# A change to a kernel

A Trainium2 kernel in raw Bass. Each change is traced through the code before it is run; then its result is given, and at the end why.

## The inputs

From the reference program:

~~~python
D_MODEL = 1024
BATCH = 1
SEQ = 256
DEPTH = 2
HEAD_DIM = 64
A_HEADS = 4
IDX_HEADS = 8
IDX_DIM = 64
DSA_TOPK_MAX = 256
DSA_IDX_SCALE = (IDX_HEADS ** -0.5) * (IDX_DIM ** -0.5)
B_HEADS = 4
MOBA_BLOCK = 256
MOBA_TOPK = 3
MOBA_Q_CHUNK = 64
C_HEADS = 8
Q_BLOCK = 128
D_FF = 2816
ROPE_THETA = 10000.0
RMS_EPS = 1e-6
A_WIDTH = A_HEADS * HEAD_DIM
B_WIDTH = B_HEADS * HEAD_DIM
C_WIDTH = C_HEADS * HEAD_DIM
MIX_WIDTH = A_WIDTH + B_WIDTH + C_WIDTH
IN_SIZES = (A_WIDTH, HEAD_DIM, HEAD_DIM, IDX_HEADS * IDX_DIM, IDX_DIM, IDX_HEADS,
            B_WIDTH, B_WIDTH, B_WIDTH,
            C_WIDTH, C_WIDTH, C_WIDTH, C_HEADS, C_WIDTH)
IN_WIDTH = sum(IN_SIZES)
CTX_LEN = 256
GRID_W = 64
N_EVEN = (DEPTH + 1) // 2
N_ODD = DEPTH // 2
EPS = 1e-6
ML_HEADS = 4
ML_DQK = 128
ML_DV = 128
ML_CHUNK = 64
ML_QK_W = ML_HEADS * ML_DQK
ML_W = ML_HEADS * ML_DV
ML_GATES = 4 * ML_HEADS
GLA_HEADS = 4
GLA_DK = 64
GLA_DV = 128
GLA_LR = 16
GLA_TAU = 16.0
GLA_CHUNK = 32
RW_HEAD = 64
def setup_inputs(seed=0):
    out = dict(first_inputs(seed))
    for name, value in second_inputs(seed + 1).items():
        if name != "x":
            out[name + "_2"] = value
    return out
def setup_inputs(seed=0):
    import zlib
    import numpy as np
    out = dict(_drawn_inputs(seed))
    spreads = {}
    factors = {'a_q_norm': 5.354,
     'a_k_norm': 4.771,
     'b_q_norm': 5.813,
     'b_k_norm': 6.247,
     'c_q_norm': 5.351,
     'c_k_norm': 4.983,
     'norm_g_2': 3.111,
     'ffn_conv_b_2': 8.0,
     'ev_conv_b_2': 200.0,
     'ev_gla_b_2': 5.902,
     'ev_head_g_2': 113.06,
     'rw_w1_2': 176.774,
     'rw_w2_2': 172.854,
     'rw_a0_2': 5.859,
     'rw_a1_2': 5.848,
     'rw_a2_2': 5.867,
     'rw_w0_2': 3.816}
    for name, (base, spread) in spreads.items():
        noise = np.random.default_rng([zlib.crc32(name.encode()), seed]).standard_normal(out[name].shape)
        drawn = base * np.exp(spread * noise) if base else spread * noise
        out[name] = jnp.asarray(drawn.astype(out[name].dtype))
    for name, factor in factors.items():
        out[name] = (out[name] * factor).astype(out[name].dtype)
    return out
~~~

## The kernel

This version passes the check below. Parts that the changes do not touch are left out, as marked.

~~~python
from contextlib import ExitStack
from collections import namedtuple
import numpy as np
import concourse.bass as bass
from concourse import mybir
F32 = mybir.dt.float32
F32R = mybir.dt.float32r
ALU = mybir.AluOpType
ACT = mybir.ActivationFunctionType
AX = mybir.AxisListType
E05 = float(np.exp(np.float64(-0.5)))
WS = 2048
# ... lines 13 to 23 left out
        for n, key in enumerate(keys):
# ... lines 25 to 42 left out
        self.eng, self.step, self.steps, self.before = eng, step, 0, None
# ... lines 44 to 54 left out
class Vector(Line):
    def tt(self, o, a, b, op, then=None):
        self.turn()
        self.done(self.eng.tensor_tensor(o, a, b, op), then)
    def tsc(self, o, a, s1, s2, op0, op1, then=None):
# ... lines 60 to 64 left out
    def stt(self, o, a, s, b, op0, op1, then=None):
        self.turn()
        self.done(self.eng.scalar_tensor_tensor(out=o, in0=a, scalar=s, in1=b, op0=op0, op1=op1), then)
    def copy(self, o, i, then=None):
        self.turn()
        self.done(self.eng.tensor_copy(o, i), then)
    def red(self, o, i, op, then=None):
        self.turn()
        self.done(self.eng.tensor_reduce(o, i, AX.X, op), then)
    def peak(self, o, i, then=None):
        self.turn()
        self.done(self.eng.tensor_reduce(o, i, AX.X, ALU.max, negate=True), then)
    def recip(self, o, i, then=None):
        self.turn()
        self.done(self.eng.reciprocal(o, i), then)
    def fill(self, o, v, then=None):
        self.turn()
        self.done(self.eng.memset(o, v), then)
    def top8(self, o, i, then=None):
        self.turn()
        self.done(self.eng.max(o, i), then)
    def drop8(self, o, m8, i, v, then=None):
        self.turn()
        self.done(self.eng.match_replace(o, m8, i, v), then)
    def scan(self, o, a, b, init, op0, op1, then=None):
# ... lines 90 to 92 left out
    def act(self, o, i, f, then=None, bias=0.0, scale=1.0, total=None):
        self.turn()
        if total is None:
            self.done(self.eng.activation(o, i, f, bias=bias, scale=scale), then)
        else:
            self.done(self.eng.activation(o, i, f, bias=bias, scale=scale, accum_out=total), then)
    def copy(self, o, i, then=None, scale=1.0):
        self.turn()
        self.done(self.eng.activation(o, i, ACT.Copy, scale=scale), then)
class Pool(Line):
    def tt(self, o, a, b, op, then=None):
# ... lines 104 to 107 left out
        self.eng, self.taken = eng, [()] * 8
    def bank(self, b, *taken_by):
        for tick in self.taken[b]:
            self.eng.wait_ge(*tick)
        self.taken[b] = taken_by
# ... lines 113 to 116 left out
    def mm(self, o, l, r, a, z, then=None):
        ins = self.eng.matmul(o, l, r, start=a, stop=z)
        if then is not None:
            ins.then_inc(*then.of.next(then.key))
    def tr(self, o, i, ident, then=None):
# ... lines 122 to 129 left out
def tile_plan(dr):
# ... lines 131 to 133 left out
    def ffn_tiles(i, gu, dn, mod=None):
        for f in range(22):
            plan.append((("gu", i, f), gu[f], WS))
        for n in range(2):
            for g in range(6):
                w = 512 * min(4, 22 - 4 * g)
                plan.append((("dn", i, n, g), dn[n, g][:, 0:w], w))
                if mod is not None and n == 0 and g < 2:
# ... lines 142 to 174 left out
    plan.append((("rwo", 0, 0), dr["rwo"][0, 0], WS))
    plan.append((("rg2",), dr["rg2"], 1024))
    for n, g in ((0, 1), (1, 0), (1, 1)):
        plan.append((("rwo", n, g), dr["rwo"][n, g], WS))
# ... lines 179 to 181 left out
HELD_OUT = {("evo", 0, 1): 4, ("evo", 1, 0): 1, ("rw2",): 3, ("rg2",): 3, ("rwo", 0, 0): 4}
# ... lines 183 to 187 left out
BEHIND_HIGH = {("rkv", 2, 1): ("rkv", 0, 2), ("rw2",): ("rkv", 0, 3), ("rwo", 0, 0): ("rw2",)}
AFTER_SCAN = (("rwo", 0, 1), ("rwo", 1, 0), ("rwo", 1, 1))
# ... lines 190 to 192 left out
    return key[0] in SPLIT and not (key[0:2] == ("gu", 5) and key[2] % 2)
def split_runs(keys):
    runs = [[]]
    for key in keys:
        if key[0] in SPLIT:
# ... lines 198 to 206 left out
def program(nc, dr, out):
    ctx = ExitStack()
    with ctx:
# ... lines 210 to 213 left out
        def signal(name, keys):
            return Signal(sem(name), keys)
# ... lines 216 to 218 left out
        psum = ctx.enter_context(nc.psum_tensor("psum", [128, 8, 512], F32))
        def bank(i):
            return psum[:, i, :]
# ... lines 222 to 273 left out
        w_free = signal("w_free", freed)
# ... lines 275 to 277 left out
        for key, _, _ in plan:
# ... lines 279 to 325 left out
        def mms(T, specs, then=None):
            for n, (o, l, r, a, z) in enumerate(specs):
                T.mm(o, l, r, a, z, then if n == len(specs) - 1 else None)
        def trs(T, specs, then=None):
# ... lines 330 to 332 left out
        NORMS = [("f", 0), ("m", 0), ("f", 1), ("f", 2), ("m", 1), ("f", 3), ("e", 1), ("e", 0), ("c", 4, 1),
                 ("c", 4, 0), ("r", 1), ("r", 0), ("c", 5, 0)]
        RAW = (("r", 1), ("r", 0))
        FB, OB = (6, 7, 2, 3), (0, 1, 4, 5)
        RAW_ROWS = ([(RAW[0], k) for k in range(4)]
                    + [(q, k) for n, p in ((0, ()), (2, (4, 5)), (4, (6, 7)))
# ... lines 339 to 348 stand in the diff
        xt_mm = signal("xt_mm", [(q, k) for q in NORMS for k in range(8)])
        xh_ok = signal("xh_ok", [x for q in NORMS if q != RAW[1]
                                 for x in (RAW_ROWS if q == RAW[0] else [(q, k) for k in range(8)])])
        xw_ok = signal("xw_ok", [(q, k) for q in SHARED for k in (0, 2, 4, 6)])
        xl_ok = signal("xl_ok", [(q, k) for q in NORMS if q not in RAW for k in range(8)])
        STAGES = [("f", 0), ("m", 0), ("f", 1), ("f", 2), ("m", 1), ("f", 3)]
        h_ok = signal("h_ok", [(s, n, tb) for s in STAGES for n in range(2) for tb in range(2)])
        GATES = [("e", 1), ("e", 0), ("c", 4, 1), ("c", 4, 0), ("r", 0), ("c", 5, 0)]
        md_ok = signal("md_ok", [(l, i) for l in range(2) for i in range(2)])
        def src_of(q):
            if q[0] == "f":
                g = P("ng")[:, ((q[1] % 2) * 2 + q[1] // 2) * 8:((q[1] % 2) * 2 + q[1] // 2) * 8 + 8]
                return h, (lambda k: g[:, k:k + 1]), None, 0, 256
            if q[0] == "m":
                g = P("ng")[:, (4 + q[1]) * 8:(4 + q[1]) * 8 + 8]
                return h, (lambda k: g[:, k:k + 1]), None, 0, 256
            l = 0 if q in (("e", 0), ("e", 1), ("c", 4, 0), ("c", 4, 1)) else 1
            part, w = (1 if q[0] == "c" else 0), q[-1]
            both = q != ("c", 5, 0)
            return ((hc if w else h), (lambda k: mD[:, 2 * part, k, w:w + 1]),
                    (lambda k: mT[l][:, 3 * part, k, w:w + 1]), 256 if both and not w else 0, 512 if both else 256)
        def scratch_of(q):
            if q in RAW:
                o = 15616 + 256 * q[1]
                return arena[:, o:o + 256].rearrange("p (t j) -> p t j", t=2), arena[:, 16128:16640]
            else:
                o = 14108 if q[0] == "c" else 13312
                x = arena[:, o:o + 3072]
            d = x[:, 256:512] if q == ("c", 4, 0) else x[:, 0:256]
            return d.rearrange("p (t j) -> p t j", t=2), x[:, 2048:2560]
# ... lines 379 to 389 left out
        def nsmall(q):
            return nsm[NORMS.index(q) % 2]
# ... lines 392 to 399 left out
        def rows_ready(q, n, t):
            if q not in SOURCE:
# ... lines 402 to 408 stand in the diff
                return 4 + k % 4
            if q in RAW:
                return FB[k] if k < 4 else OB[k - 4]
            return (0, 1, 4, 5)[k % 4] if q == ("e", 1) else k
        def x_place(q, k):
            return (k + 4) % 8 if q in (("f", 1), ("f", 3)) else k
        def norm_squares(A, q, n, ts=range(2)):
            src = src_of(q)[0]
# ... lines 417 to 431 stand in the diff
                A.eng.wait_ge(*xt_mm[q, k])
                A.act(xh(256)[:, x_place(q, k), :], bank(norm_bank(q, k))[:, 0:256], ACT.Identity, xh_ok((q, k)), scale=scale(k))
        def rows_dve(D, q, ks):
            scale = src_of(q)[1]
            for k in ks:
                o = x_place(q, k)
                D.eng.wait_ge(*xh_ok[q, k])
                D.stt(xl(256)[:, o, :], bank(norm_bank(q, k))[:, 0:256], scale(k), xh(256)[:, o, :].bitcast(F32),
                      ALU.mult, ALU.subtract, xl_ok((q, k)))
        def turn_rows(T, q, ks):
            src = src_of(q)[0]
            for k in ks:
                b = norm_bank(q, k)
                T.bank(b, xl_ok[q, k])
                for t in range(2):
                    if k % 4 == 0:
                        T.eng.wait_ge(*rows_ready(q, k // 4, t))
                    T.mm(bank(b)[:, 128 * t:128 * t + 128], src[:, t, 128 * k:128 * k + 128], ident, True, True,
                         xt_mm((q, k)) if t else None)
        def late_act(A, q):
            norm_squares(A, q, 1)
            rows_act(A, q, range(4, 8))
            norm_root(A, q)
# ... lines 455 to 458 left out
        def late_dve(D, q):
            sm = nsmall(q)
# ... lines 461 to 463 left out
            norm_means(D, q)
            rows_dve(D, q, range(4, 8))
            if q in LATE_GATES:
                D.eng.wait_ge(*rs_ok[q])
                D.tsc(sm[:, 18:20], sm[:, 16:18], 0.5, None, ALU.mult, None, rh_ok(q))
            split_on(split_dve, D, key)
        def row_factors_pe(T, q):
            sm = nsmall(q)
            T.bank(6, rb_ok[q])
            T.eng.wait_ge(*rs_ok[q])
            for t in range(2):
                T.mm(bank(6)[:, 128 * t:128 * t + 128], sm[:, 16 + t:17 + t].to_broadcast([128, 128]), ident, True, True,
                     rb_mm(q) if t else None)
        def row_high(A, q, k):
# ... lines 478 to 484 stand in the diff
                A.act(o, p, ACT.Identity, xh_ok((q, k)), scale=scale(k), bias=shift(k))
            if q in SHARED and k % 2 == 0:
                A.act(whole_of(q, k), p, ACT.Identity, xw_ok((q, k)), scale=scale(k), bias=shift(k))
        def row_low(D, q, k):
            src, scale, shift, c0, cols = src_of(q)
# ... lines 490 to 496 stand in the diff
            elif shift is None:
                D.stt(lo, p, scale(k), hi, ALU.mult, ALU.subtract, xl_ok((q, k)))
            else:
                x = whole_of(q, k) if q == ("c", 5, 0) else ntmp[:, :]
                D.tsc(x, p, scale(k), shift(k), ALU.mult, ALU.add)
                D.tt(lo, x, hi, ALU.subtract, xl_ok((q, k)))
        def norm_act(A, q):
            if q in LATE:
                late_act(A, q)
# ... lines 506 to 512 stand in the diff
                norm_root(A, q)
            if q == FFN1[0]:
                split_act(A, ("gu", 0, 0))
                se.wait_ge(ld_prm, 16)
            if shift is not None:
# ... lines 518 to 520 left out
            if q in LAST:
                split_on(split_act, A, LAST[q])
            if q == FFN1[0]:
# ... lines 524 to 543 stand in the diff
                late_dve(D, q)
# ... lines 545 to 551 stand in the diff
                ve.wait_ge(ld_prm, 16)
            for k in range(8):
# ... lines 554 to 560 left out
        def norm_pe(T, q, ks=range(8)):
            te = T.eng
            src = src_of(q)[0]
            for k in ks:
                b = norm_bank(q, k)
                T.bank(b, xh_ok[q, k] if q in RAW else xl_ok[q, k])
                for t in range(2):
                    if k == 0:
# ... lines 569 to 574 stand in the diff
        silu_ok = signal("silu_ok", [(i, f) for i in range(4) for f in range(22)])
        img_ok = signal("img_ok", [(i, f) for i in (4, 5) for f in range(22)])
# ... lines 577 to 579 left out
        hh_ok = signal("hh_ok", [(i, u) for i in FFNS for u in (["half"] + list(range(12)) if i == 4 else range(22))])
        hl_ok = signal("hl_ok", [(i, u) for i in FFNS for u in (["half"] + list(range(12)) if i == 4 else range(22))])
# ... lines 582 to 600 left out
        def half_products(T, k, cols, b, wt, o, then=None):
# ... lines 602 to 605 left out
        def conv_entry_pe(T):
            tiles = [("gu", 4, f) for f in range(2)]
            def chunk(k, cols):
                for f, key in enumerate(tiles):
                    for half in range(2):
                        b = 2 * f + half
                        if k == 0 and cols == CTX:
                            T.eng.wait_ge(*w_lo[key])
                            T.bank(b, prod_ok[4, f] if half else gate_free(4, f))
                        then = None
                        if k == 7 and cols == LAT:
                            then = w_free(key) if half else gate_mm((4, f))
                        half_products(T, k, cols, b, (high(key), low(key)), 1024 * half + 128 * k, then)
            norm_pe(T, CONV[0], range(4))
            for k in range(8):
                T.eng.wait_ge(*xl_ok[CONV[0], k])
                if k == 7:
                    norm_pe(T, CONV[1], range(4))
                chunk(k, CTX)
                if k < 4:
                    norm_pe(T, CONV[0], (k + 4,))
            for k in range(8):
                T.eng.wait_ge(*xl_ok[CONV[1], k])
                chunk(k, LAT)
                if k < 4:
                    norm_pe(T, CONV[1], (k + 4,))
        def conv_entry_act(A):
            row_high(A, CONV[0], 0)
            gate_squares(A, ("e", 0), 1, (1,))
            row_high(A, CONV[0], 1)
            gate_root(A, ("e", 0))
            for k in (2, 3, 4):
                row_high(A, CONV[0], k)
            norm_squares(A, CONV[1], 0)
            row_high(A, CONV[0], 5)
            norm_squares(A, CONV[1], 1, (0,))
            row_high(A, CONV[0], 6)
            norm_squares(A, CONV[1], 1, (1,))
            norm_root(A, CONV[1])
            row_high(A, CONV[0], 7)
            for k in range(8):
                row_high(A, CONV[1], k)
            split_on(split_act, A, LAST[CONV[1]])
        def conv_entry_dve(D):
            row_low(D, CONV[0], 0)
            gate_factors(D, ("e", 0))
            row_low(D, CONV[0], 1)
            gate_mult(D, ("e", 0), 1, (1,))
            row_low(D, CONV[0], 2)
            gate_add(D, ("e", 0), 0)
            row_low(D, CONV[0], 3)
            gate_add(D, ("e", 0), 1, (0,))
            row_low(D, CONV[0], 4)
            gate_add(D, ("e", 0), 1, (1,))
            row_low(D, CONV[0], 5)
            norm_means(D, CONV[1])
            row_low(D, CONV[0], 6)
            norm_diagonal(D, CONV[1])
            row_low(D, CONV[0], 7)
            for k in range(8):
                row_low(D, CONV[1], k)
            split_on(split_dve, D, LAST[CONV[1]])
# ... lines 668 to 686 left out
        def down_bank(i, n, tb):
            return (2 + 4 * n + tb) % 8 if i == 4 else (6 + tb if n == 0 else 2 + tb)
# ... lines 689 to 697 stand in the diff
            return yd_ok[i, n, tb] if tb % 2 else ya_ok[i, n, tb]
        def ffn_pe(T, i):
            te = T.eng
            tok = 512 if i == 4 else 256
            norms = norms_of(i)
# ... lines 703 to 708 stand in the diff
            x_hi, x_lo = xh(tok), xl(tok)
            def gate_up(f, ks):
# ... lines 711 to 713 left out
                for half in range(2):
                    b = 2 * (f % 3) + half
                    if ks[0] == 0:
                        T.bank(b, up_free(i, f) if half else gate_free(i, f))
                    for k in ks:
                        if f == 0 and half == 0:
                            for q in norms:
                                te.wait_ge(*xl_ok[q, k])
                        o = 1024 * half + 128 * k
                        x = x_place(norms[0], k)
                        then = None if k < 7 else w_free(key) if half else gate_mm((i, f))
# ... lines 725 to 741 left out
            tbs = range(tok // 128)
            for n in range(2):
                for g, blocks_here in down_steps(i, n, tbs):
# ... lines 745 to 747 left out
                    if i == 4:
                        te.wait_ge(*hl_ok[i, m if m else "half"])
                    elif n == 0:
                        te.wait_ge(*hl_ok[i, 4 * g + chunks(g) - 1])
                    for tb in blocks_here:
# ... lines 753 to 755 left out
                        for k in range(chunks(g)):
# ... lines 757 to 764 left out
                            if k == chunks(g) - 1:
                                if tb == tbs[-1]:
                                    then = w_free(key)
                                elif g == 5:
# ... lines 769 to 775 left out
                    if n and g == 0:
# ... lines 777 to 779 left out
                        elif i == 5:
# ... lines 781 to 783 left out
                    elif i == 4 and n == 0 and g == 2:
# ... lines 785 to 808 left out
        def ffn_act(A, i):
# ... lines 810 to 844 left out
            for n in range(2):
                for g in range(6):
                    if i == 4:
# ... lines 848 to 851 left out
                        elif m < 11:
# ... lines 853 to 856 left out
                    if n == 0 and i == 3 and g == 1:
                        norm_begin(A, ("e", 1))
                        norm_squares(A, ("e", 1), 1)
                    if n == 0 and i == 3 and g == 2:
                        norm_root(A, ("e", 1))
# ... lines 862 to 867 left out
                    if n and g == 1:
                        for q in GATED[i]:
                            gate_squares(A, q, 0)
# ... lines 871 to 875 left out
                        mod_act(A, 1, 11)
                if i >= 4:
# ... lines 878 to 884 stand in the diff
                                norm_squares(A, RAW[0], 0)
                                norm_squares(A, RAW[0], 1)
            if i == 4:
                norm_root(A, RAW[0])
                gate_squares(A, GATED[i][1], 1)
        GATED = {i: [] for i in range(4)}
        GATED.update({4: [("c", 4, 1), ("c", 4, 0)], 5: [("c", 5, 0)]})
# ... lines 892 to 903 left out
        def high_opening(A):
            for half in range(2):
                k = slice(2 * half, 2 * half + 2)
                A.eng.wait_ge(*prod_ok[4, 2 * half + 1])
                A.copy(HH4[:, 0, k, :], hT[:, k, :], hh_ok((4, 0) if half else (4, "half")))
        def low_opening(D):
            for half in range(2):
                k = slice(2 * half, 2 * half + 2)
                key = (4, 0) if half else (4, "half")
# ... lines 913 to 923 left out
        def conv_taps(D, i, f):
# ... lines 925 to 929 left out
            for j in range(1, 9):
                r, c = j // 3, j % 3
                D.stt(al, g[:, r:r + 4, c:c + 64], w9[:, l, j, f:f + 1], al, ALU.mult, ALU.add,
                      conv_ok((i, f)) if j == 8 and i == 5 else None)
            if i == 4:
                ac = a[:, 0:256]
                D.tsc(ac, IMC[:, f % 2, 0:256], w9[:, l, 3, f:f + 1], fcb[:, l, f:f + 1], ALU.mult, ALU.add)
                for j in (1, 2):
                    D.stt(ac, IMC[:, f % 2, j:j + 256], w9[:, l, 3 + j, f:f + 1], ac, ALU.mult, ALU.add,
# ... lines 939 to 982 left out
        def ffn_dve(D, i):
# ... lines 984 to 1006 left out
            for n in range(2):
                for g in range(6):
                    if i == 4:
# ... lines 1010 to 1015 left out
                        elif m < 11:
# ... lines 1017 to 1027 left out
                    if n and g == 2:
                        for q in GATED[i]:
                            gate_mult(D, q, 0)
# ... lines 1031 to 1034 left out
                for tb in range(2 if i < 4 else 0):
                    ve.wait_ge(*down_done(i, n, tb))
                    d = h[:, tb, 512 * n:512 * n + 512]
# ... lines 1038 to 1043 stand in the diff
                        gate_factors(D, GATES[2])
                        gate_add(D, GATES[2], 0)
# ... lines 1046 to 1053 stand in the diff
        PP = arena[:, 0:7584].rearrange("p (b n) -> p b n", b=2)
        HT = arena[:, 7584:12704].rearrange("p (a t) -> p a t", a=20)
# ... lines 1056 to 1074 left out
        HEADS = ([("a", i, 4 + i // 2, i % 2, 19, V0) for i in range(4)]
# ... lines 1076 to 1158 left out
        def mixer_pe(T, l):
# ... lines 1160 to 1162 left out
            for n in range(8):
                w = WIN[n]
                for g in TWO:
# ... lines 1166 to 1168 left out
                    for tb in TWO:
# ... lines 1170 to 1173 left out
                        for k in range(4):
                            if n == 0 and tb == 0:
                                te.wait_ge(*xl_ok[("m", l), 4 * g + k])
# ... lines 1177 to 1187 left out
            for s in range(20):
# ... lines 1189 to 1199 left out
                elif step:
# ... lines 1201 to 1234 left out
        def index_scores(T, l, tb, j, b):
# ... lines 1236 to 1239 left out
            half = slice(64 * (j % 2), 64 * (j % 2) + 64)
            for a in TWO:
                T.mm(bank(b)[:, 256 * a:256 * a + N], HT[half, j // 2 * 2 + a, 128 * tb:128 * tb + 128],
                     HT[half, 18, 0:N], True, True, ix_mm((l, tb, j)) if a else None)
# ... lines 1244 to 1266 left out
        def scores_pe(T, l, it):
# ... lines 1268 to 1276 left out
            for a, hd in enumerate(heads):
                _, _, qi, half, ki, _ = HEADS[hd]
# ... lines 1279 to 1388 left out
        def behind_act(A, l):
            se = A.eng
            def squares(ph, tb):
                x = PP[:, tb, QKCOLS[ph]]
                A.act(MSQ[tb][:, 0:x.shape[1]], x, ACT.Square, qs_ok((l, ph, tb)))
            def roots(ph, tb):
# ... lines 1395 to 1397 left out
                A.act(x, x, ACT.Sqrt, qr_ok((l, ph, tb)))
# ... lines 1399 to 1404 left out
            for stop in range(32):
# ... lines 1406 to 1408 left out
                elif stop == 12:
                    roots(0, 0)
                    roots(0, 1)
                elif stop == 19:
                    squares(1, 0)
                    squares(1, 1)
                elif stop == 23:
                    for j in range(4):
                        take_heads(A, l, j, 6 + j % 2)
                elif stop == 24:
# ... lines 1419 to 1422 left out
                elif stop == 25:
                    relu(0, 0)
                    relu(0, 1)
                elif stop == 27:
# ... lines 1427 to 1432 left out
                elif stop == 28:
                    relu(1, 0)
                    relu(1, 1)
                elif stop == 29:
                    relu(1, 2)
                elif stop == 31:
# ... lines 1439 to 1485 left out
        def heads_dve(D, l, it):
# ... lines 1487 to 1491 left out
            D.recip(sl, sl)
# ... lines 1493 to 1498 left out
        def behind_dve(D, l):
            ve = D.eng
            def means(ph, tb):
# ... lines 1502 to 1506 left out
                D.recip(b, a, qm_ok((l, ph, tb)))
# ... lines 1508 to 1528 left out
            for stop in range(16):
# ... lines 1530 to 1532 left out
                elif stop == 7:
                    scaled(0, 0)
                    gained(0)
                elif stop == 8:
                    rotated(0)
                elif stop == 9:
# ... lines 1539 to 1541 left out
                elif stop == 10:
                    rotated(1)
                elif stop == 11:
# ... lines 1545 to 1547 left out
                    D.stt(v, u, -1.0, u, ALU.mult, ALU.min, lfv_ok(l))
                    D.tsc(wi, PP[:, :, IW0:IW0 + 8], (8 ** -0.5) * (64 ** -0.5), None, ALU.mult, None)
                elif stop == 12:
                    means(1, 0)
                    means(1, 1)
                elif stop == 13:
                    scaled(1, 0)
                    scaled(1, 1)
                elif stop == 15:
                    ve.wait_ge(*lfx_ok[l])
                    D.stt(lf3, u, 0.0, v, ALU.min, ALU.subtract, lf_ok(l))
                yield
        def index_dve(D, l):
            ve = D.eng
            m8 = small[:, 200:208]
            for tb in TWO:
                N = 128 * (tb + 1)
                for j in range(8):
                    if j % 4 == 0:
                        ve.wait_ge(*rl_ok[l, tb, j // 2 + 1])
                    D.stt(WK[:, 0:N], RL[tb][j // 4][:, j % 4, 0:N], wi[:, tb, j:j + 1], WK[:, 0:N] if j else cm[tb],
# ... lines 1569 to 1582 left out
            D.peak(st[:, it % 4, 0:2], bank(QKB[it % 3]).rearrange("p (a t) -> p a t", a=2)[:, :, 0:N], mx_ok((l, it)))
        def mod_final(D, l, i):
# ... lines 1585 to 1595 stand in the diff
            dst = hc if q[-1] else h
            if q[0] == "c":
                y, scr = CY[:, 0:2] if q[-1] or q[1] == 5 else CY[:, 2:4], arena[:, 15360:15872]
            elif q[0] == "e":
                y, scr = YO[:, 0:2] if q[-1] else YO[:, 2:4], arena[:, 10256:10768]
            else:
                y, scr = RYO, wide[:, 20480:20992]
            return dst, y, 2 * (q[0] == "c") + 1, q[-1], scr, sm, (0, 2, 2, 4, 4, 4)[i]
        def gate_ready(q, n, j):
# ... lines 1605 to 1608 left out
            return (wo_d if j else wo_a)[n]
        def gate_squares(A, q, n, js=range(2)):
            dst, y, col, w, scr, sm, b = gate_of(q)
            if n == 0 and (q[0], q[-1]) != ("e", 0):
                A.act(small[:, 216:217], ident[:, 0:1], ACT.Sqrt)
            for j in js:
# ... lines 1615 to 1624 stand in the diff
            for n in TWO:
                T.bank(b + n, gd_ok[q, n])
# ... lines 1627 to 1629 left out
        def gate_mult(D, q, n, js=TWO):
            dst, y, col, w, scr, sm, b = gate_of(q)
            D.eng.wait_ge(*gb_mm[q, n])
            for j in js:
# ... lines 1634 to 1651 stand in the diff
            for n in TWO:
                gate_add(D, q, n)
# ... lines 1654 to 1672 left out
        RB, RG = [[arena[:, 10256 + 1024 * j + 512 * i:10768 + 1024 * j + 512 * i] for i in TWO] for j in TWO]
# ... lines 1674 to 1769 left out
        def ev_entry_pe(T):
# ... lines 1771 to 1780 left out
            for c in range(4):
                for k in range(8):
                    if c == 0:
                        T.eng.wait_ge(*xl_ok[("e", 1), k])
# ... lines 1785 to 1789 left out
            for k in range(8):
                T.eng.wait_ge(*xl_ok[("e", 0), k])
# ... lines 1792 to 1973 left out
        def gates_turned(T, z, what):
            te = T.eng
            if what == "gc":
                T.bank(7, row_d[z, "gc"])
                te.wait_ge(*row_d[z, "g"])
                src, b = RG[z], 7
            else:
# ... lines 1981 to 1983 left out
                src = RB[z]
# ... lines 1985 to 2058 left out
        def mlstm_dve(D):
            ve = D.eng
            for t in range(4):
# ... lines 2062 to 2068 left out
                for z in [x for x in TWO if t == x]:
# ... lines 2070 to 2074 left out
                    for a0, a1, step in [(0, 512, 1)] if z == 0 else [(255, None, -1), (511, 255, -1)]:
                        src = RG[z][0:4, a0:a1:step]
# ... lines 2077 to 2581 left out
        RYO = wide[:, 12288:14336].rearrange("p (b n) -> p b n", b=2)
# ... lines 2583 to 2679 left out
        wo_a, wo_d = [signal(n, TWO) for n in ("wo_a", "wo_d")]
# ... lines 2681 to 2688 left out
        def single(g, key, y=0):
# ... lines 2690 to 2717 left out
        def scan_pe(T, g):
# ... lines 2719 to 2725 left out
            def half(j):
# ... lines 2727 to 3009 left out
        def scan_dve(D, g):
# ... lines 3011 to 3032 left out
            for n in ROUNDS:
# ... lines 3034 to 3088 left out
                elif old and m < 8 and g == 0:
# ... lines 3090 to 3159 left out
        def x_parts_high(A, i, cs=range(8)):
# ... lines 3161 to 3163 left out
        def x_parts_low(D, i, cs=range(8)):
# ... lines 3165 to 3167 left out
        def mix_block(D, i, to, c, then, lo=0):
            D.stt(to[:, c, :], XX[:, c, lo:512], mu[:, i, c:c + 1], XT[:, c, lo:512], ALU.mult, ALU.add, then)
# ... lines 3170 to 3205 left out
        def rwkv_pe(T):
            te = T.eng
            norm_pe(T, RAW[0])
            norm_pe(T, RAW[1], FOUR)
# ... lines 3210 to 3213 left out
            for c in range(8):
# ... lines 3215 to 3217 left out
                if c in (0, 2):
                    norm_pe(T, RAW[1], (4 + c, 5 + c))
# ... lines 3220 to 3259 left out
            for i in range(AHEAD):
                value_item_pe(T, i)
# ... lines 3262 to 3274 stand in the diff
                for k in FOUR:
                    if n == 0 and tb == 0:
                        T.eng.wait_ge(*yg_ok[4 * g + k])
                    then = None
                    if k == 3:
                        then = w_free(key) if tb else wo_mm(n) if g else None
                    T.mm(bank(b), KK[:, 4 * g + k, 128 * tb:128 * tb + 128], w[:, 512 * k:512 * k + 512],
                         g == 0 and k == 0, g == 1 and k == 3, then)
        def rwkv_act(A):
            se = A.eng
            se.wait_ge(*md_ok[1, 0])
            gate_root(A, GATES[3])
            for q, k in RAW_ROWS[0:2]:
                row_high(A, q, k)
            norm_squares(A, RAW[1], 0)
            norm_squares(A, RAW[1], 1)
            row_high(A, *RAW_ROWS[2])
            norm_root(A, RAW[1])
            for n, (q, k) in enumerate(RAW_ROWS[3:]):
                row_high(A, q, k)
                if q == RAW[1] and k > 1:
# ... lines 3296 to 3314 left out
            for k in range(8):
# ... lines 3316 to 3320 left out
                elif k == 5:
                    rkv_high(A, 2, 0)
                    A.act(small[:, 216:217], ident[:, 0:1], ACT.Sqrt)
                    se.wait_ge(*rw_mm["kk", 7])
                    A.act(ROOTS, bank(4)[0:16, :], ACT.Sqrt, rw_act(("root", 0)))
# ... lines 3326 to 3337 left out
            se.wait_ge(*yg_ok[7])
            split_three(split_act, A, 4)
# ... lines 3340 to 3347 stand in the diff
            A.copy(K[:, k, :], bank(FB[k % 4]))
            if k > 3:
                A.eng.wait_ge(*rw_mm["kk", k - 4])
            A.act(SQUARES[k % 4], bank(FB[k % 4]), ACT.Square, rw_act(("kk", k)), scale=kv[:, 0, k:k + 1])
        def low_act(A, i):
# ... lines 3353 to 3356 left out
            elif i == 5:
# ... lines 3358 to 3375 left out
        def latent_shift(D, c):
            D.eng.wait_ge(*xh_ok[RAW[1], c])
# ... lines 3378 to 3389 left out
        def context_shift(D, q):
# ... lines 3391 to 3393 left out
            D.eng.wait_ge(*xh_ok[RAW[0], 2 * q + 1])
            D.tt(XX[:, 2 * q:2 * q + 2, a:b], XT[:, 2 * q:2 * q + 2, a - n:b - n], XT[:, 2 * q:2 * q + 2, a:b], ALU.subtract)
            D.tsc(XX[:, 2 * q:2 * q + 2, e:e + 1], XT[:, 2 * q:2 * q + 2, e:e + 1], -1.0, None, ALU.mult, None)
        def rwkv_dve(D):
            ve = D.eng
            norm_factors(D, RAW[0])
            gate_mult(D, GATES[3], 1, (0,))
            D.tsc(okv, kv[:, 1, :], -1.0, 1.0, ALU.mult, ALU.add)
            gate_end(D, GATES[3])
            context_shift(D, 0)
            norm_factors(D, RAW[1])
# ... lines 3405 to 3440 left out
            D.recip(ROOTS, ROOTS, n4_ok("root"))
# ... lines 3442 to 3449 left out
            for k in range(8):
                D.stt(BV[:, k, :], R[:, k, :], kv[:, 2, k:k + 1], K[:, k, 256:512], ALU.mult, ALU.mult, rw_dve(("rk", k)))
# ... lines 3452 to 3462 left out
                value_item_dve(D, i)
            lead(outputs_dve(D, 0), outputs_dve(D, 1), items_within(value_item_dve, D, FILL_DVE))
# ... lines 3465 to 3478 stand in the diff
            T = Tensor(eng)
            eng.wait_ge(ld_cst, 16)
# ... lines 3481 to 3542 left out
        def _(eng):
# ... lines 3544 to 3546 left out
            for key, src, w in issue_order(plan):
# ... lines 3548 to 3553 left out
                if key == ("ra1",):
                    eng.wait_ge(*xt_mm[RAW[0], 7])
                if key == ("gu", 4, 0):
                    eng.wait_ge(*mt_mm[1, 10])
                if key in AFTER_SCAN:
                    for g in TWO:
# ... lines 3560 to 3567 stand in the diff
            eng.wait_ge(stored, 64)
def constants():
# ... lines 3570 to 3708 left out
def more_layout(a, x):
# ... lines 3710 to 3728 left out
    a["rwo"] = tile_nk(x["rw_w_o_2"][0], [512] * 2)
# ... lines 3730 to 3758 left out
~~~

## The check

Each version is built for the chip and then run in the instruction-level simulator with its race detector on. The run must end, and the outputs must be finite and agree with the reference within bounds. A version can fail by a data race, a semaphore race, a deadlock, NaN or inf, wrong values, a read of memory that it has not written, or a refusal by the build. The simulator fills memory that was never written with NaN and refuses most reads of bytes that still belong to an earlier tile.

## Change 1, to the kernel above

~~~diff
--- before.py
+++ after.py
@@ -339,10 +339,11 @@
                        for q, ks in ((RAW[1], (n, n + 1)), (RAW[0], p)) for k in ks] + [(RAW[1], k) for k in (6, 7)])
         LATE = (("m", 0), ("f", 1), ("f", 2), ("m", 1), ("f", 3))
         CONV = (("c", 4, 1), ("c", 4, 0))
+        ENTRY5 = ("c", 5, 0)
         SHARED = (("e", 1), ("e", 0)) + CONV + (("c", 5, 0),)
-        sq_ok = signal("sq_ok", NORMS)
-        ms_ok = signal("ms_ok", NORMS)
-        rs_ok = signal("rs_ok", NORMS)
+        sq_ok = signal("sq_ok", NORMS[:-1] + [ENTRY5 + (t,) for t in range(2)])
+        ms_ok = signal("ms_ok", NORMS[:-1] + [ENTRY5 + (t,) for t in range(2)])
+        rs_ok = signal("rs_ok", NORMS[:-1] + [ENTRY5 + (t,) for t in range(2)])
         xs_ok = signal("xs_ok", [(q, t) for q in NORMS if q not in LATE for t in range(2)])
         LATE_GATES = [q for q in LATE if q[0] == "f"]
         rb_mm, rb_ok, rh_ok = [signal(n, LATE_GATES) for n in ("rb_mm", "rb_ok", "rh_ok")]
@@ -402,7 +403,12 @@
                 return (ld_x if q == ("f", 0) else ld_ctx), 16
             s = SOURCE[q]
             return h_ok[s, n, t] if s in STAGES else ga_ok[s, n, t]
+        def norm_place(q, k):
+            o = 256 * (k % 2) if q == ENTRY5 else 0
+            return bank(norm_bank(q, k))[:, o:o + 256]
         def norm_bank(q, k):
+            if q == ENTRY5:
+                return (6, 7, 2, 1)[k // 2]
             if q in LATE:
                 return (4, 5, 6, 7, 6, 7, 4, 5)[k]
             if q == ("e", 0) or q in CONV:
@@ -417,15 +423,21 @@
             sm = nsmall(q)
             for t in ts:
                 A.eng.wait_ge(*rows_ready(q, n, t))
-                A.act(scratch_of(q)[1], src[:, t, 512 * n:512 * n + 512], ACT.Square, sq_ok(q) if n and t else None,
+                then = None
+                if n:
+                    then = sq_ok(q + (t,)) if q == ENTRY5 else sq_ok(q) if t else None
+                A.act(scratch_of(q)[1], src[:, t, 512 * n:512 * n + 512], ACT.Square, then,
                       scale=1.0 / 32, total=sm[:, 2 * n + t:2 * n + t + 1])
         def norm_begin(A, q):
             A.act(nsmall(q)[:, 20:21], ident[:, 0:1], ACT.Sqrt)
             norm_squares(A, q, 0)
-        def norm_root(A, q):
-            sm = nsmall(q)
-            A.eng.wait_ge(*ms_ok[q])
-            A.act(sm[:, 16:18], sm[:, 16:18], ACT.Sqrt, rs_ok(q))
+        def token_half(q, t):
+            return (q, 0, 2) if t is None else (q + (t,), t, t + 1)
+        def norm_root(A, q, t=None):
+            key, a, b = token_half(q, t)
+            x = nsmall(q)[:, 16 + a:16 + b]
+            A.eng.wait_ge(*ms_ok[key])
+            A.act(x, x, ACT.Sqrt, rs_ok(key))
         def rows_act(A, q, ks):
             scale = src_of(q)[1]
             for k in ks:
@@ -478,7 +490,7 @@
             src, scale, shift, c0, cols = src_of(q)
             A.eng.wait_ge(*xt_mm[q, k])
             o = (XT if q in RAW else xh(cols))[:, k, c0:c0 + 256]
-            p = bank(norm_bank(q, k))[:, 0:256]
+            p = norm_place(q, k)
             if shift is None:
                 A.act(o, p, ACT.Identity, xh_ok((q, k)), scale=scale(k))
             else:
@@ -490,7 +502,7 @@
             D.eng.wait_ge(*xh_ok[q, k])
             hi = xh(cols)[:, k, c0:c0 + 256].bitcast(F32)
             lo = xl(cols)[:, k, c0:c0 + 256]
-            p = bank(norm_bank(q, k))[:, 0:256]
+            p = norm_place(q, k)
             if q in SHARED and k % 2 == 0:
                 D.eng.wait_ge(*xw_ok[q, k])
                 D.tt(lo, whole_of(q, k), hi, ALU.subtract, xl_ok((q, k)))
@@ -506,7 +518,7 @@
                 return
             src, scale, shift, c0, cols = src_of(q)
             se = A.eng
-            if q not in RAW + CONV + (("e", 1),):
+            if q not in RAW + CONV + (("e", 1), ENTRY5):
                 if q not in NEXT.values():
                     norm_begin(A, q)
                 norm_squares(A, q, 1)
@@ -524,20 +536,22 @@
                 split_act(A, ("gu", 0, 1))
                 split_act(A, ("gu", 0, 2))
                 A.act(P("cc"), P("cc"), ACT.Silu, cc_ok(0))
-        def norm_means(D, q):
+        def norm_means(D, q, t=None):
+            key, a, b = token_half(q, t)
             sm = nsmall(q)
-            D.eng.wait_ge(*sq_ok[q])
-            D.stt(sm[:, 8:10], sm[:, 0:2], 1e-6, sm[:, 2:4], ALU.add, ALU.add)
-            D.recip(sm[:, 16:18], sm[:, 8:10], ms_ok(q))
+            D.eng.wait_ge(*sq_ok[key])
+            D.stt(sm[:, 8 + a:8 + b], sm[:, a:b], 1e-6, sm[:, 2 + a:2 + b], ALU.add, ALU.add)
+            D.recip(sm[:, 16 + a:16 + b], sm[:, 8 + a:8 + b], ms_ok(key))
         def norm_factors(D, q):
             norm_means(D, q)
             norm_diagonal(D, q)
-        def norm_diagonal(D, q):
+        def norm_diagonal(D, q, half=None):
+            key, a, b = token_half(q, half)
             sm = nsmall(q)
-            D.eng.wait_ge(*rs_ok[q])
+            D.eng.wait_ge(*rs_ok[key])
             if q == ("e", 0):
                 D.eng.wait_ge(*xt_mm[q[:-1] + (1,), 7])
-            for t in range(2):
+            for t in range(a, b):
                 D.tsc(scratch_of(q)[0][:, t, :], ident, sm[:, 16 + t:17 + t], None, ALU.mult, None, xs_ok((q, t)))
         def norm_dve(D, q):
             if q in LATE:
@@ -545,7 +559,7 @@
                 return
             src, scale, shift, c0, cols = src_of(q)
             ve = D.eng
-            if q not in CONV + (("e", 1),):
+            if q not in CONV + (("e", 1), ENTRY5):
                 norm_factors(D, q)
             if q == FFN1[0]:
                 split_dve(D, ("gu", 0, 0))
@@ -569,6 +583,15 @@
                         te.wait_ge(*xs_ok[q, t])
                     T.mm(bank(b)[:, 128 * t:128 * t + 128], src[:, t, 128 * k:128 * k + 128], scratch_of(q)[0][:, t, :],
                          True, True, xt_mm((q, k)) if t else None)
+        def entry_turns_pe(T, q):
+            src = src_of(q)[0]
+            for t in range(2):
+                T.eng.wait_ge(*xs_ok[q, t])
+                for k in range(8):
+                    if t == 0 and k % 2 == 0:
+                        T.bank(norm_bank(q, k), xl_ok[q, k], xl_ok[q, k + 1])
+                    T.mm(norm_place(q, k)[:, 128 * t:128 * t + 128], src[:, t, 128 * k:128 * k + 128],
+                         scratch_of(q)[0][:, t, :], True, True, xt_mm((q, k)) if t else None)
         FFNS = range(6)
         gate_mm = signal("gate_mm", [(i, f) for i in FFNS for f in range(22)])
         down_mm = signal("down_mm", [(i, n, tb) for i in FFNS for n in range(2) for tb in range(3 if i == 4 else 1)])
@@ -689,9 +712,10 @@
         def down_done(i, n, tb):
             return w_free["dn", i, n, 5] if tb == (3 if i == 4 else 1) else down_mm[i, n, tb]
         def down_steps(i, n, tbs):
-            if (i, n) != (4, 1):
+            if i < 4 or n == 0:
                 return [(g, tbs) for g in range(6)]
-            return [(g, tbs) for g in range(4)] + [(g, tbs[2 * j:2 * j + 2]) for j in range(2) for g in (4, 5)]
+            w = len(tbs) // 2
+            return [(g, tbs) for g in range(4)] + [(g, tbs[w * j:w * j + w]) for j in range(2) for g in (4, 5)]
         def y_done(i, n, tb):
             if i < 4:
                 return h_ok[("f", i), n, tb]
@@ -703,6 +727,8 @@
             late = norms[0] in LATE
             if i == 4:
                 conv_entry_pe(T)
+            elif i == 5:
+                entry_turns_pe(T, ENTRY5)
             elif not late:
                 for q in norms:
                     norm_pe(T, q)
@@ -878,7 +904,11 @@
                     for tb in ((0, 2) if i == 4 else (0,)):
                         se.wait_ge(*down_done(i, n, tb))
                         A.copy(CY[:, tb, 512 * n:512 * n + 512], bank(down_bank(i, n, tb)), ya_ok((i, n, tb)))
-                        if n and tb == 0:
+                        if n and i == 5:
+                            for j in TWO:
+                                gate_squares(A, GATED[i][0], 1, (j,))
+                                gate_root(A, GATED[i][0], j)
+                        elif n and tb == 0:
                             gate_squares(A, GATED[i][0], 1)
                             gate_root(A, GATED[i][0])
                             if i == 4:
@@ -1038,6 +1068,8 @@
                     factor = nsmall(norms[0])[:, 18 + tb:19 + tb] if i else 0.5
                     D.stt(d, bank(down_bank(i, n, tb)), factor, d, ALU.mult, ALU.add, h_ok((("f", i), n, tb)))
                 for tb in () if i < 4 else (1, 3) if i == 4 else (1,):
+                    if i == 5 and n:
+                        gate_half(D, GATES[5], 0)
                     ve.wait_ge(*down_done(i, n, tb))
                     D.copy(CY[:, tb, 512 * n:512 * n + 512], bank(down_bank(i, n, tb)), yd_ok((i, n, tb)))
                     if i == 4 and n and tb == 1:
@@ -1046,8 +1078,7 @@
                         gate_mult(D, GATES[2], 1)
                         gate_add(D, GATES[2], 1)
                     if i == 5 and n:
-                        gate_mult(D, GATES[5], 1, (0,))
-                        gate_end(D, GATES[5])
+                        gate_half(D, GATES[5], 1)
         TWO = range(2)
         WIN = [512] * 7 + [208]
         IW0, CF0, V0, BV0, CV0, CG0 = 2432, 2440, 2448, 2512, 2768, 3280
@@ -1585,11 +1616,13 @@
             D.stt(mD[:, 2 * i, :, :], mT[l][:, 3 * i + 1, :, :], 1.0, bc(ng2[:, l, 2 * i, :], 2), ALU.add, ALU.mult)
             D.tt(mD[:, 2 * i + 1, :, :], mT[l][:, 3 * i + 2, :, :], bc(ng2[:, l, 2 * i + 1, :], 2), ALU.mult, md_ok((l, i)))
         gb_mm = signal("gb_mm", [(q, n) for q in GATES for n in TWO])
-        ga_ok = signal("ga_ok", [(q, n, j) for q in GATES for n in TWO for j in TWO])
+        HALVED = GATES[4:6]
+        ga_ok = signal("ga_ok", [(q, n, j) for q in GATES[0:4] for n in TWO for j in TWO]
+                       + [(q, n, j) for q in HALVED for j in TWO for n in TWO])
         BESIDE = (GATES[0:2], GATES[2:4], GATES[4:5], GATES[5:6])
         gs_ok = signal("gs_ok", [(q, n, j) for qs in BESIDE for n in TWO for q in qs for j in TWO])
         gd_ok = signal("gd_ok", [(q, n) for qs in BESIDE for n in TWO for q in qs])
-        gm_ok, gr_ok = [signal(n, GATES) for n in ("gm_ok", "gr_ok")]
+        gm_ok, gr_ok = [signal(n, GATES[0:4] + [q + (j,) for q in HALVED for j in TWO]) for n in ("gm_ok", "gr_ok")]
         def gate_of(q):
             i = GATES.index(q)
             sm = small[:, 224 + 12 * (i % 2):236 + 12 * (i % 2)]
@@ -1615,10 +1648,11 @@
                 A.eng.wait_ge(*gate_ready(q, n, j))
                 A.act(scr, y[:, j, 512 * n:512 * n + 512], ACT.Square, gs_ok((q, n, j)), scale=1.0 / 32,
                       total=sm[:, 2 * n + j:2 * n + j + 1])
-        def gate_root(A, q):
-            sm = gate_of(q)[5]
-            A.eng.wait_ge(*gm_ok[q])
-            A.act(sm[:, 8:10], sm[:, 8:10], ACT.Sqrt, gr_ok(q))
+        def gate_root(A, q, j=None):
+            key, a, b = token_half(q, j)
+            x = gate_of(q)[5][:, 8 + a:8 + b]
+            A.eng.wait_ge(*gm_ok[key])
+            A.act(x, x, ACT.Sqrt, gr_ok(key))
         def gate_pe(T, q):
             dst, y, col, w, scr, sm, b = gate_of(q)
             T.eng.wait_ge(*md_ok[1 if q[0] == "r" or q[1] == 5 else 0, 1 if q[0] == "c" else 0])
@@ -1634,18 +1668,24 @@
                 D.eng.wait_ge(*gs_ok[q, n, j])
                 yj = y[:, j, 512 * n:512 * n + 512]
                 D.tt(yj, yj, bank(b + n), ALU.mult, gd_ok((q, n)) if j else None)
-        def gate_factors(D, q):
+        def gate_factors(D, q, j=None):
+            key, a, b = token_half(q, j)
             sm = gate_of(q)[5]
-            D.eng.wait_ge(*gs_ok[q, 1, 1])
-            D.stt(sm[:, 4:6], sm[:, 0:2], 1e-6, sm[:, 2:4], ALU.add, ALU.add)
-            D.recip(sm[:, 8:10], sm[:, 4:6], gm_ok(q))
+            D.eng.wait_ge(*gs_ok[q, 1, b - 1])
+            D.stt(sm[:, 4 + a:4 + b], sm[:, a:b], 1e-6, sm[:, 2 + a:2 + b], ALU.add, ALU.add)
+            D.recip(sm[:, 8 + a:8 + b], sm[:, 4 + a:4 + b], gm_ok(key))
         def gate_add(D, q, n, js=range(2)):
             dst, y, col, w, scr, sm, b = gate_of(q)
-            D.eng.wait_ge(*gr_ok[q])
             for j in js:
+                D.eng.wait_ge(*gr_ok[q + (j,) if q in HALVED else q])
                 d = dst[:, j, 512 * n:512 * n + 512]
                 D.stt(d, y[:, j, 512 * n:512 * n + 512], sm[:, 8 + j:9 + j], d, ALU.mult, ALU.add,
                       ga_ok((q, n, j)))
+        def gate_half(D, q, j):
+            gate_mult(D, q, 1, (j,))
+            gate_factors(D, q, j)
+            for n in TWO:
+                gate_add(D, q, n, (j,))
         def gate_end(D, q):
             gate_factors(D, q)
             gate_mult(D, q, 1, (1,))
@@ -3262,13 +3302,14 @@
             lead(outputs_pe(T, 0), outputs_pe(T, 1), items_within(value_item_pe, T, FILL_PE))
             rows_out_pe(T, 0, 1)
             gate_pe(T, ("r", 0))
-            rows_out_pe(T, 1, 0)
-            rows_out_pe(T, 1, 1)
-        def rows_out_pe(T, n, g):
+            for tb in TWO:
+                for g in TWO:
+                    rows_out_pe(T, 1, g, (tb,))
+        def rows_out_pe(T, n, g, tbs=TWO):
             key = ("rwo", n, g)
             T.eng.wait_ge(*landed(key))
             w = raw(key)
-            for tb in TWO:
+            for tb in tbs:
                 b = 2 * n + tb
                 if g == 0:
                     T.bank(b, wo_d[n] if tb else wo_a[n])
@@ -3340,8 +3381,14 @@
             for n in TWO:
                 se.wait_ge(*wo_mm[n])
                 A.copy(RYO[:, 0, 512 * n:512 * n + 512], bank(2 * n), wo_a(n))
-                gate_squares(A, ("r", 0), n)
-            gate_root(A, ("r", 0))
+                gate_squares(A, ("r", 0), n, TWO[0:2 - n])
+            for j in TWO:
+                if j:
+                    gate_squares(A, ("r", 0), 1, (1,))
+                gate_root(A, ("r", 0), j)
+                for n in TWO:
+                    norm_squares(A, ENTRY5, n, (j,))
+                norm_root(A, ENTRY5, j)
         def keys_act(A, k):
             A.eng.wait_ge(*tile_done(1, k))
             A.act(KK[:, k, :], bank(FB[k % 4]), ACT.Identity, scale=kv[:, 0, k:k + 1])
@@ -3465,14 +3512,16 @@
             D.fill(IMG, 0.0)
             D.fill(IMC, 0.0, cleared(5))
             split_three(split_dve, D, 4)
-            for n in TWO:
-                if n:
-                    gate_mult(D, GATES[4], 1, (0,))
-                ve.wait_ge(*w_free["rwo", n, 1])
-                D.copy(RYO[:, 1, 512 * n:512 * n + 512], bank(2 * n + 1), wo_d(n))
-                if n == 0:
-                    gate_mult(D, GATES[4], 0)
-            gate_end(D, GATES[4])
+            ve.wait_ge(*w_free["rwo", 0, 1])
+            D.copy(RYO[:, 1, 0:512], bank(1), wo_d(0))
+            gate_mult(D, GATES[4], 0)
+            for j in TWO:
+                if j:
+                    ve.wait_ge(*w_free["rwo", 1, 1])
+                    D.copy(RYO[:, 1, 512:1024], bank(3), wo_d(1))
+                gate_half(D, GATES[4], j)
+                norm_means(D, ENTRY5, j)
+                norm_diagonal(D, ENTRY5, j)
         block = ctx.enter_context(nc.Block())
         @block.tensor
         def _(eng):
@@ -3560,8 +3609,8 @@
                         eng.wait_ge(*sc_mm[g][15, "y"])
                 into = apart_in[key[0] in ("rg1", "ra2")] if key[0] in APART else slot_in[slot_of[key]]
                 eng.dma_start(raw(key), src).then_inc(into, 16)
-            for n in TWO:
-                for j in TWO:
+            for j in TWO:
+                for n in TWO:
                     half = slice(512 * n, 512 * n + 512)
                     eng.wait_ge(*ga_ok[("c", 5, 0), n, j])
                     eng.dma_start(out[:, j, half], h[:, j, half]).then_inc(stored, 16)
~~~

### Trace

1. Hunks in order.
- `ENTRY5 = ("c", 5, 0)`: `sq_ok`, `ms_ok`, `rs_ok` get one key per token half for it.
- `norm_place`, `norm_bank`: ENTRY5 rows go two to a bank, banks 6, 7, 2, 1, at columns 0 or 256.
- `norm_squares`, `norm_root`, `norm_means`, `norm_diagonal`: an optional token half.
- `row_high`, `row_low`: the PSUM operand becomes `norm_place(q, k)`.
- `norm_act`, `norm_dve`: ENTRY5 skips squares, root and factors.
- `entry_turns_pe`: new, token half outside, rows inside; called for `i == 5`.
- `down_steps`: the split tail also for `i == 5, n == 1`.
- `ffn_act`, `ffn_dve`: the c5 gate runs by token half.
- `ga_ok`, `gm_ok`, `gr_ok`: keys for `HALVED`; `gate_root`, `gate_factors`, `gate_add`, `gate_half` follow.
- `rows_out_pe`: a `tbs` argument, n=1 with tb outside g.
- rwkv tails on Scalar and Vector: half by half, with the ENTRY5 norm inside.
- Output DMA: j outside n.

2. Do the increments follow the key lists? GATES[4] is ("r",0) and GATES[5] is ("c",5,0). For r0, `gs_ok` lists (n0,j0), (n0,j1), (n1,j0), (n1,j1). Scalar runs `TWO[0:2 - n]`: n=0 gives j 0,1; n=1 gives j 0; then (1,(1,)). The order agrees. `ga_ok` for HALVED is j outside n, and `gate_half` adds n=0,1 for one j. `gm_ok` and `gr_ok` get r0+(0,), r0+(1,), c50+(0,), c50+(1,), as the calls come. `sq_ok` gets (c50,0) then (c50,1), each at n=1. The earlier `gate_end(D, GATES[3])` uses key q through `token_half(q, None)`, which is listed. This closes.

3. Can the rwkv tail lock? PE: `gate_pe(r0)`, then tb0 g0, tb0 g1 (raises `wo_mm(1)`), tb1 g0 (w_free rwo,1,0), tb1 g1 (w_free rwo,1,1). Scalar for n=1 waits `wo_mm[1]`, copies bank 2, raises `wo_a(1)`, squares (1,0). Vector's `gate_half(r0, 0)` needs `gs_ok[q,1,0]` and `gb_mm[q,1]`, raises `gm_ok`; Scalar's root raises `gr_ok`; two adds raise `ga_ok`; Scalar squares h[:,0]; Vector means; Scalar root; Vector diagonal. Only then does Vector wait `w_free["rwo",1,1]`, which PE reaches without any of that. Scalar's squares (1,1) wait `wo_d[1]`, raised by Vector's copy. There is no cycle in the printed waits. The slot assignment behind `landed` is left out.

4. Are the halves of the small columns right? t=0: `sm[:, 8:9]` from `sm[:, 0:1]` and `sm[:, 2:3]`, reciprocal into `sm[:, 16:17]`. t=1 uses 9, 1, 3, 17. Scalar's accumulator column is 2n+t, so half 0 waits on columns 0 and 2 only. The c50 set is `nsm[12 % 2]`, the r0 set the other. The two gates' sets in `small` are 224:236 and 236:248. Closed.

5. Does `down_steps` for `i == 5` keep its signals? tbs is range(2), w=1, so the tail is (4,tb0), (5,tb0), (4,tb1), (5,tb1). At tb0 g5 the code raises `down_mm`; tb1 raises `w_free` for g4, then g5. `down_done(5,1,0)` is `down_mm`, and `down_done(5,1,1)` is `w_free["dn",5,1,5]`. For i=4, w=2 gives the old list. Vector's `gate_half(D, GATES[5], 0)` before the tb1 wait needs `ya_ok(5,1,0)` and Scalar's squares, neither of which waits for tb1. Scalar's squares j=1 wait `yd_ok`, which Vector raises after half 0; half 0's root precedes them on Scalar. This closes.

6. Is memory for the norm free earlier? ENTRY5's diagonal is `arena[:, 14108:14364]` and the square scratch 16156:16668. Both are now written while PE may still read `KK` and the rwo tiles for tb1. Where `KK` lies is left out, so nothing is decided here. h[:,0] is written by Vector's adds, then read by Scalar after `ga_ok` and by PE after `xs_ok`, a later Vector increment. Closed for h.

7. Does `T.bank` cover the takeover of banks 6, 7, 2, 1? `T.bank(norm_bank(q, k), xl_ok[q, k], xl_ok[q, k + 1])` waits for the old takers: `wo_a[1]` for bank 2, `wo_d[0]` for bank 1. The next writer waits for both rows' `xl_ok`. On even rows `row_low` waits `xw_ok`, so Scalar's two reads are covered. Every matmul has start and stop True, so nothing accumulates and cleared bits do no harm. Entry and exit are ordered.

8. What happens inside a shared bank in the t=1 pass? PE issues k=0 into bank 6 columns 128:256 and raises `xt_mm((q, 0))`. Next on PE, with no wait between, comes k=1 into bank 6 columns 384:512. Scalar's `row_high(A, q, 0)` waits only `A.eng.wait_ge(*xt_mm[q, k])` with k=0, then reads `norm_place(q, 0)`, bank 6 columns 0:256, and for the even row reads it again into `whole_of`. Is the k=1 write ordered before that read? Scalar waits for `xt_mm[q, 0]`, not `xt_mm[q, 1]`. Is the read ordered before the write? `T.bank` runs only at `t == 0 and k % 2 == 0`, so PE waits for no reader in t=1. Nothing orders the two.

9. Are disjoint columns enough? The Trainium skill's PSUM page says that a TensorE write and a ScalarE read on one bank and quadrant at the same time collide even at disjoint columns, and that guarding goes by bank, not by address. Both accesses cover all 128 partitions, so every quadrant is shared. The same holds for k=2/3 in bank 7, 4/5 in bank 2 and 6/7 in bank 1.

10. Is overlap likely in time? By then Scalar has finished `norm_root(A, ENTRY5, 1)`, whose result feeds PE's t=1 diagonal, so Scalar can stand at the wait for row 0 when k=0 completes. PE already has k=1 behind it. Scalar delayed by other work would miss k=1, but no line forces this.

11. Is there a like case between Scalar and Vector? Vector's even rows read `whole_of`, not PSUM; row 1 is read from bank 6 after `xh_ok[q,1]`, when Scalar moves to row 2 in bank 7. Those two stay apart. In the old layout each row had its own bank and `xt_mm` followed its last write, so PE and Scalar were apart too; packing the rows removed that.

12. Weighing: signal orders, waits, half columns and output stores close. One fault stands: in `entry_turns_pe` the odd row's t=1 matmul writes a bank that Scalar may already be reading for the even row, with no semaphore between. Values would be right if only bytes counted, so a pass is possible if bank conflicts are judged by address. The forecast is a data race by PSUM bank conflict on bank 6, k=0 against k=1.

Verdict before the run: it fails with a data race (chance of passing: 36 in 100).

### Result

The version failed with a data race.

~~~text
PsumBankConflict: PSUM bank conflict (core 0): Activation READ(psum) and the earlier PE WRITE(psum) both use PSUM bank 6, partitions 0-31, and nothing orders them: the earlier instruction is PE instruction #15876 and engine Activation is only synchronized with PE instructions through #15875.
Prior Instruction I-19035 :  PE Matmult out=[dt.float32@psum_set+3456:[[4096, 128], [1, 128]]] in=[dt.float32@arena_55_set+14236:[[18688, 128], [1, 128]], dt.float32@h_set+1152:[[2048, 128], [1, 128]]] start_tensor_calc=True stop_tensor_calc=True tile_size=(128, 128) tile_position=(0, 0)  update:S[xt_mm]++1
Current Instruction I-26180 : ACT Activation wait:S[rs_ok]>=14 out=[dt.float32r@x_both_52_set:[[8192, 128], [1, 256]]] in=[dt.float32@psum_set+3072:[[4096, 128], [1, 256]], dt.float32@modT1_set+48:[[96, 128], [1, 1]], dt.float32@modD_set+32:[[64, 128], [1, 1]], 0] func=ActivationFunctionType.Identity  update:S[xh_ok]++1
~~~

## Trying a fix

Steps 8 and 9 found this. PE #15876 writes `psum_set+3456`, bank 6 from column 384, the t=1 half of row 1; the Activation reads `psum_set+3072`, row 0, synchronized only through #15875. Scalar has to wait for the pair's odd row; a PE wait would lock, since row 1 must finish first.

~~~diff
--- before.py
+++ after.py
@@ -489,5 +489,5 @@
         def row_high(A, q, k):
             src, scale, shift, c0, cols = src_of(q)
-            A.eng.wait_ge(*xt_mm[q, k])
+            A.eng.wait_ge(*xt_mm[q, k | 1 if q == ENTRY5 else k])
             o = (XT if q in RAW else xh(cols))[:, k, c0:c0 + 256]
             p = norm_place(q, k)
~~~

`k | 1` makes rows 0, 2, 4 and 6 wait for rows 1, 3, 5 and 7, so all four shared banks are fully written before Scalar reads them. Vector's odd read follows `xh_ok`, and the next writer waits for both rows' `xl_ok`. PE reaches every odd row without a reader of the pair, so no lock arises and no count changes. The remaining risk is a fault that this one hid, in left-out lines or the new final tail. Chance of passing: 85 in 100.

The patched version passed the check.

The run confirms that this one wait closes the reported conflict and that no other fault showed in the simulator; the patched version was not run on a chip. The patch cures the fault and gives up only the overlap that was the fault. The try's "a PE wait would lock" is false, and so Scalar did not have to be the one that waits: row 0's two reads need only `xt_mm[q, 0]` from the t=1 pass, so PE could wait for both of them before writing row 1.

## Why change 1 failed

The deciding rule is the one on the Trainium skill's PSUM page: guard by bank × quadrant, not by address. Disjoint columns do not help.

Before the change `norm_bank` gave each of these rows its own bank, and `xt_mm` followed PE's last write to that bank, so the same wait in `row_high` was enough.

On a chip the skill page reports `PSUM_COLLISION` and mostly wrong data for the reader when such accesses overlap. That overlap in this kernel was not run.

The trace in hindsight. Steps 8 and 9 decided it, and both hold. The result settles step 12's doubt: the checker judges by bank, not by address. Step 6 left the place of `KK` open and step 3 the slots behind `landed`, both left out. In step 5 the line under `elif g == 5:` that raises `down_mm` is left out too, so that point was inferred. The patched version, which changes only the wait, passed, which makes a fault in any of these unlikely.

To carry over. When a change packs two rows into the same quadrants of one PSUM bank, check that every reader's wait covers PE's last write there, not only to its own columns, or that PE waits for the reader before writing the other half.
